# A change to a kernel

A Trainium2 kernel in raw Bass. Each change is traced through the code before it is run; then its result is given, and at the end why.

## The inputs

From the reference program:

~~~python
D_MODEL = 1024
BATCH = 1
SEQ = 256
DEPTH = 2
CHUNK = 64
N_MIXERS = 2
N_SB_LAYERS = (DEPTH + 1) // 2
N_RG_LAYERS = DEPTH // 2
SB_HEADS = 16
SB_HEAD_DIM = D_MODEL // SB_HEADS
Q_BLOCK = 128
RG_WIDTH = D_MODEL
RG_BLOCKS = 16
RG_BLOCK_DIM = RG_WIDTH // RG_BLOCKS
RG_CONV = 4
RG_C = 8.0
D_FF = 4 * D_MODEL
EPS = 1e-6
DEPTH_2 = 1
N_META = 16
CONV_CH = 512
CONV_KERNEL = 31
RWKV_WIDTH = 512
RWKV_HEAD = 64
RWKV_HEADS = RWKV_WIDTH // RWKV_HEAD
RANK_W = 64
RANK_A = 64
RANK_G = 128
N_BRANCH = 2
SHIFT_TOTAL = 3 * RWKV_WIDTH + RANK_W + RANK_A + RANK_G
IN_SPLITS = [CONV_CH, 2 * CONV_CH, 2 * CONV_CH + SHIFT_TOTAL]
IN_TOTAL = 2 * CONV_CH + SHIFT_TOTAL + N_BRANCH * D_MODEL
RWKV_SPLITS = [RWKV_WIDTH, 2 * RWKV_WIDTH, 3 * RWKV_WIDTH, 3 * RWKV_WIDTH + RANK_W, 3 * RWKV_WIDTH + RANK_W + RANK_A]
PEER_HEADS = 8
PEER_NKEYS = 128
PEER_EXPERTS = PEER_NKEYS * PEER_NKEYS
PEER_DHALF = 128
PEER_TOPK = 16
TOK_BLOCK = 256
RMS_EPS = 1e-6
LN_EPS = 1e-5
GN_EPS = 64e-5
def setup_inputs(seed=0):
    out = dict(first_inputs(seed))
    for name, value in second_inputs(seed + 1).items():
        if name != "x":
            out[name + "_2"] = value
    return out
def setup_inputs(seed=0):
    import zlib
    import numpy as np
    out = dict(_drawn_inputs(seed))
    spreads = {}
    factors = {'rg_conv_b': 2.675,
     'rg_b_a': 53.542,
     'rg_b_x': 25.585,
     'g_mix_2': 3.629,
     'conv_b_2': 28.884,
     'conv_ln_g_2': 40.568,
     'conv_ln_b_2': 43.136,
     'w_up_2': 6.665,
     'k_k_2': 18.789,
     'k_a_2': 3.194,
     'gn_g_2': 49.368,
     'gn_b_2': 47.184,
     'g_ffn_2': 25.792,
     'g_final_2': 31.603}
    for name, (base, spread) in spreads.items():
        noise = np.random.default_rng([zlib.crc32(name.encode()), seed]).standard_normal(out[name].shape)
        drawn = base * np.exp(spread * noise) if base else spread * noise
        out[name] = __import__('jax').numpy.asarray(drawn.astype(out[name].dtype))
    for name, factor in factors.items():
        out[name] = (out[name] * factor).astype(out[name].dtype)
    return out
~~~

## The kernel

This version passes the check below. Parts that the changes do not touch are left out, as marked.

~~~python
import math
import concourse.bass as bass
from concourse import mybir
from contextlib import ExitStack
F32 = mybir.dt.float32
F32R = mybir.dt.float32r
U32 = mybir.dt.uint32
ALU = mybir.AluOpType
ACT = mybir.ActivationFunctionType
AX = mybir.AxisListType
P = 128
D = 1024
KT = D // P
SEQ = 256
META = 16
TOK = META + SEQ
FF = 4 * D
HEADS = 16
HD = 64
CONV = 4
CK = 31
RW = 512
RT = RW // P
RH = RW // HD
CH = 64
NCH = 5
WT = NCH * CH
PADC = CH - META
ZT = 14
# ... lines 30 to 33 left out
EPS, LN_EPS, GN_EPS = 1e-6, 1e-5, 64e-5
DECAY = -math.exp(-0.5)
LEVELS = 6
RING = 4
SLOT = 2048
BANKS = 8
# ... lines 40 to 42 left out
BSEL = 32
LAG = 2
DIAGS = 8
UNITS = 4
# ... lines 47 to 53 stand in the diff
    for _name in "qk":
        QKV += [(_name, 2 * _s, 0), (_name, 2 * _s + 1, 0)]
QKV_SLOTS = []
# ... lines 57 to 67 left out
class Plan:
    def __init__(self):
        self.n, self.at, self.uses = 0, {}, [0] * BANKS
    def add(self, name, bank=None):
        b = self.n % BANKS if bank is None else bank
        self.n += 1
        self.at[name] = (self.n, b, self.uses[b])
        self.uses[b] += 1
    def mark(self, name):
        self.n += 1
        self.at[name] = (self.n, None, None)
    def loop(self, name, rounds, banks, more=0):
        self.at[name] = (self.n, list(banks), [self.uses[b] for b in banks])
        self.n += rounds * len(banks) * (1 + more)
        for b in banks:
# ... lines 83 to 94 stand in the diff
                plan.add(f"{name}{m}", 5 + turn % 3)
                turn += 1
            elif half == 0:
                plan.mark(f"v{m}_half")
# ... lines 99 to 145 left out
    for tt in range(3):
        for s in range(3):
            plan.add(f"nat{s}_{tt}")
    for tt in range(3):
# ... lines 150 to 153 left out
        for tt in range(3):
            plan.add(f"Y{lv}_{tt}")
        for tt in range(3):
# ... lines 157 to 159 left out
    for tt in range(3):
# ... lines 161 to 230 left out
for _name, _count in (("qkv", 12), ("wo", 4), ("up0", 16), ("down0", 16), ("rg_in", 8), ("rg_o", 4),
                      ("up1", 16), ("down1", 16), ("w_rwkv", 7), ("w_conv", 4), ("w_gate0", 4), ("w_gate", 4),
                      ("rwkv_out", 2), ("conv_out", 2), ("wo2", 4), ("w_q", 8)):
    SLOTS[_name] = _at
# ... lines 235 to 241 stand in the diff
    _end = min([_t for _t in SLOTS.values() if _t > _s], default=N_SLOTS)
    UNIT[_name] = len(UNITS_OF)
    for _j in range(_s, _s if _name in ("w_gate0", "w_q") else _end):
        _kind = ("wide" if _name in ("rwkv_out", "conv_out") else
                 "rows" if _name == "qkv" and QKV_SLOTS[_j][0] == 2 else "columns")
        UNITS_OF += [(_j, 0, _kind), (_j, 1, _kind)]
N_UNITS = len(UNITS_OF)
assert all(UNIT[f"up{_l}"] % 8 == 0 and SLOTS[f"up{_l}"] % RING == 0 for _l in range(2))
# ... lines 250 to 276 left out
    for n, (s, _, _) in enumerate(UNITS_OF):
        rel[s] = (True, n + 1)
    return rel
def build(nc, x, norm_mix, norm_mlp, mlp_w1, mlp_w2, sb_w_qkv, sb_w_o, rg_w_in, rg_conv_w,
# ... lines 281 to 285 left out
    with ctx:
        def sb(name, shape, dt=F32):
            return ctx.enter_context(nc.sbuf_tensor(name, shape, dt))
        def sem(name):
            return ctx.enter_context(nc.semaphore(name))
        plan = make_plan()
        release = make_release(plan)
        used_at = make_used_at(plan)
        bank = [ctx.enter_context(nc.psum_tensor(f"bank{b}", [P, 512], F32)) for b in range(BANKS)]
        wring = sb("wring", [P, RING, SLOT])
        xT = sb("xT", [P, KT, TOK])
        sq = sb("sq", [P, KT, TOK])
        hT = sq
        with ExitStack() as stack:
            h_hl = [stack.enter_context(nc.sbuf_tensor(f"h_{part}", [P, KT, TOK], F32R)) for part in ("high", "low")]
        h_raw = sb("h_raw", [P, 2 * KT * TOK])
        rs = sb("rs", [P, WT])
        rtmp = sb("rtmp", [P, WT])
        par = sb("par", [P, 320])
# ... lines 305 to 316 left out
        eye = sb("eye", [P, CH])
        lvl = sb("lvl", [P, 2 * LEVELS, CH])
        reset = sb("reset", [P, WT])
        updown = sb("updown", [P, RW])
        gup = sb("gup", [P, RW])
        lamc = sb("lamc", [P, 5, KT])
        omka = sb("omka", [P, RT])
# ... lines 324 to 329 stand in the diff
            with ExitStack() as stack:
                for t in tensors:
                    if isinstance(t, int):
                        stack.enter_context(nc.sbuf_tensor(f"gap{at}_{t}", [P, t - at], F32))
                        at = t
# ... lines 335 to 340 left out
        (w_a, m_hl), _ = overlay(("w_a", UNITS, KT * P), 10240, ("m", KT, SEQ))
        (u_hl,), SPLIT_END = overlay(2 * UNITS * KT * P, ("u", FF // P, SEQ))
        (y1_hl, y0_hl, w_d, w_c), _ = overlay(("y1", RT, SEQ), 3256, ("y0", RT, SEQ), SPLIT_D, ("w_d", UNITS, KT * P), SPLIT_C,
                                      ("w_c", UNITS, KT * P))
        ARENA = 29990
        arena = sb("arena", [P, ARENA])
        def area(at, *shape):
            size = math.prod(shape)
            assert at + size <= ARENA, (at, shape)
            flat = arena[:, at:at + size]
            if len(shape) == 1:
                return flat
            if len(shape) == 2:
                return flat.rearrange("p (a b) -> p a b", b=shape[1])
            return flat.rearrange("p (a b c) -> p a b c", b=shape[1], c=shape[2])
# ... lines 356 to 361 stand in the diff
        xg = area(20480, KT, SEQ)
        gate = area(8192, KT, SEQ)
        xraw = area(10240, KT, SEQ + CONV - 1)
# ... lines 365 to 367 left out
        U, gg, bonus = area(0, RT, CK - 1 + TOK), area(1208, RT, SEQ), area(2232, RT, SEQ)
# ... lines 369 to 408 left out
        def grow(j):
# ... lines 410 to 413 left out
            if j < 13:
                return h_raw[:, (j - 9) * D:(j - 8) * D]
            if j < 21:
                s = SLOTS["w_q"] + 4 + (j - 13) // 2
                return wring[:, s % RING, ((j - 13) % 2) * D:((j - 13) % 2 + 1) * D]
            t = (sq if j < 23 else xT)[:].rearrange("p k n -> p (k n)")
# ... lines 420 to 427 stand in the diff
        x_ready, sq_ready, mean_ready, rs_ready, h_ready = map(sem, (
            "x_ready", "sq_ready", "mean_ready", "rs_ready", "h_ready"))
        lnz_ready, sp_ready, cum_done, w_ready, o_done = map(sem, (
            "lnz_ready", "sp_ready", "cum_done", "w_ready", "o_done"))
        relu_ready, u_whole, u_high, u_low = map(sem, ("relu_ready", "u_whole", "u_high", "u_low"))
        h_whole, h_high, w_high, w_split, gate_high, y_high, y_split, mix_high = map(sem, (
            "h_whole", "h_high", "w_high", "w_split", "gate_high", "y_high", "y_split", "mix_high"))
        mix_split, gab_ready = sem("mix_split"), sem("gab_ready")
        lam_ready, xc_ready, ri_ready, at_ready, m_ready, mroot_ready, y_ready = map(sem, (
            "lam_ready", "xc_ready", "ri_ready", "at_ready", "m_ready", "mroot_ready", "y_ready"))
        zf_ready, kks_ready, lw_ready, kkn_ready, ksq_ready, lp_ready, p_ready, rk_ready, kb_ready = map(sem, (
            "zf_ready", "kks_ready", "lw_ready", "kkn_ready", "ksq_ready", "lp_ready", "p_ready",
            "rk_ready", "kb_ready"))
        mt_ready, yc_ready, st_ready, owk_ready, osq_ready = map(sem, (
            "mt_ready", "yc_ready", "st_ready", "owk_ready", "osq_ready"))
        cy_ready, csq_ready, cin_ready, cin_sig, yb_in, mix_ready = map(sem, (
            "cy_ready", "csq_ready", "cin_ready", "cin_sig", "yb_in", "mix_ready"))
        io_ready, eidx_ready, gsel_ready, gsel_exp = map(sem, (
            "io_ready", "eidx_ready", "gsel_ready", "gsel_exp"))
        row_loaded = [sem(f"row_loaded{j}") for j in range(GR)]
        slot_free = [sem(f"slot_free{j}") for j in range(GR)]
        slot_seen, dots_ready, gelu_ready, coef_ready, diag_ready = map(sem, (
            "slot_seen", "dots_ready", "gelu_ready", "coef_ready", "diag_ready"))
        y_ready2, fsum_ready, fin_ready, out_written = map(sem, (
# ... lines 452 to 454 left out
        real = slice(META, TOK)
        block = ctx.enter_context(nc.Block())
        def wait_group(eng, name):
            n, b, _ = plan.at[name]
            eng.wait_ge(group_done, n)
            return bank[b]
        def free(name):
            return bank_free[plan.at[name][1]]
# ... lines 463 to 477 left out
        def _(sp_):
            def load(s, src, kt, cols):
                if s >= RING:
                    is_split, n = release[s - RING]
                    sp_.wait_ge(w_split if is_split else group_done, n)
                dst = wring[:, s % RING, 0:kt * cols].rearrange("p (k n) -> p k n", n=cols)
                sp_.dma_start(dst, src).then_inc(w_loaded[s % RING], 16)
# ... lines 485 to 488 left out
            def load_mlp(layer):
# ... lines 490 to 494 left out
                with sp_.Fori(0, 3, 1) as i:
                    for j in range(RING):
                        sp_.wait_ge(w_split, i * (2 * RING) + (n0 + 2 * (j + 1)))
                        sp_.dma_start(wring[:, (s0 + j) % RING, :].rearrange("p (k n) -> p k n", n=256),
                                      up[:, :, bass.ds(i * RING + (RING + j), 1), :].rearrange("p k r n -> p k (r n)")
                                      ).then_inc(w_loaded[(s0 + j) % RING], 16)
                with sp_.Fori(0, 4, 1) as i:
                    for j in range(RING):
# ... lines 503 to 511 stand in the diff
            sp_.dma_start(keyT, sub_keys[0].rearrange("h c n d -> n (h c) d")).then_inc(keys_loaded, 16)
            load_mlp(0)
            for j in range(8):
                c0 = (D if j < 4 else 0) + 256 * (j % 4)
                load(SLOTS["rg_in"] + j, rg_w_in[0].rearrange("(k p) n -> p k n", p=P)[:, :, c0:c0 + 256], KT, 256)
# ... lines 517 to 528 left out
            for tt in range(2):
                sp_.wait_ge(fin_ready, tt + 1)
                sp_.dma_start(out[0, tt * P:(tt + 1) * P, :], yacc[tt]).then_inc(out_written, 16)
            sp_.wait_ge(out_written, 32)
        @block.gpsimd
        def _(pool):
            chain = [0]
            def link(ins):
                chain[0] += 1
                ins.then_inc(pool_chain, 1)
                pool.wait_ge(pool_chain, chain[0])
            g = nc.gpsimd
            def keep(t, pattern, base, mult, fill=0.0):
                link(g.affine_select(out=t, in_=t, compare_op=ALU.is_ge, fill=fill, base=base,
                                     pattern=pattern, channel_multiplier=mult))
# ... lines 544 to 549 stand in the diff
            keep(neg_tri[:], [[-1, P]], 0, 1)
            link(g.memset(attn_mask[:], 1.0))
# ... lines 552 to 565 stand in the diff
            keep(hs, [[HD, 2], [0, HD]], HD - 1, -1)
            link(g.tensor_scalar(head_mean[:], head_sum[:], 1.0 / HD, None, ALU.mult))
            def diagonal(dst, make):
# ... lines 569 to 571 left out
            def tri(step, base, mult):
# ... lines 573 to 596 left out
                diagonal(lvl[:, LEVELS + lv, :], block_st)
            link(g.memset(reset[:], 1.0))
            link(g.memset(reset[:].rearrange("p (c j) -> p c j", j=CH)[:, :, 0:1], 0.0))
# ... lines 600 to 605 stand in the diff
                wv = w[0].rearrange("(k two) i j -> two i k j", two=2)
                for half in range(2):
                    pool.dma_start(bd[half * HD:(half + 1) * HD, s_, :, half * HD:(half + 1) * HD],
                                   wv[half]).then_inc(bd_loaded, 16)
# ... lines 610 to 633 left out
        def _(act):
            chain = [0]
            a = nc.scalar
            def link(ins):
# ... lines 638 to 657 stand in the diff
                    s = UNITS_OF[n][0]
                    act.wait_ge(w_loaded[s % RING], 16 * (s // RING + 1))
                    if n >= UNITS and n not in (range(UNIT["w_gate"], UNIT["w_gate"] + UNITS)):
                        act.wait_ge(group_done, used_at[n - UNITS])
                    a.activation(unit(n, 0), raw_unit(n), ACT.Copy).then_inc(w_high, 1)
                split[0] += count
            def mlp(layer):
                n0, banks, used = plan.at[f"up{layer}"]
                hidden = FF // P
                for j in range(hidden):
                    act.wait_ge(group_done, n0 + j + 1)
# ... lines 669 to 671 left out
                    a.activation(t, bank[banks[b]][:, 0:SEQ], ACT.Relu).then_inc(bank_free[banks[b]], 1)
                    act.wait_ge(bank_free[banks[b]], used[b] + j // BANKS + 1)
                    act.sem_inc(relu_ready, 1)
                    a.activation(u_hl[0][:, j, :], t, ACT.Square).then_inc(u_high, 1)
                    split_high()
                split_high(MLP_UNITS - hidden - UNITS)
# ... lines 678 to 684 stand in the diff
                    if units:
                        split_high()
                    act.wait_ge(x_ready, KT * j + kt + 1)
                    a.activation(sq[:, kt, c], xT[:, kt, c], ACT.Square).then_inc(sq_ready, 1)
                    if whole == 1:
                        high(kt)
# ... lines 691 to 715 stand in the diff
                        act.wait_ge(sp_ready, h - AHEAD + 1)
                    t = lnz[:, h % AHEAD, :]
                    link(a.activation(t, pb[:, 0:384], ACT.Abs))
                    link(a.activation(t, t, ACT.Exp, scale=-1.0))
                    a.activation(t, t, ACT.Ln, bias=1.0).then_inc(lnz_ready, 1)
                for h in heads_at(step - CUM_LAG):
# ... lines 722 to 728 left out
                    a.activation(wexp[:, h % AHEAD, :], bank[plan.at[f"z{h}"][1]][:, 0:384],
                                 ACT.Exp).then_inc(free(f"z{h}"), 1)
# ... lines 731 to 734 left out
            wait_out(act, "par")
# ... lines 736 to 738 left out
            a.activation(lamc[:, 2, :], lamc[:, 1, :], ACT.Ln, bias=1.0).then_inc(lam_ready, 1)
            norm(2, whole=2, after=UNITS)
            def sigmoids(m):
                pb = wait_group(act, f"ri{m}")
                a.activation(rS[:, m, :], pb[:, 0:SEQ], ACT.Sigmoid,
                             bias=par[:, 10 * KT + m:10 * KT + m + 1]).then_inc(ri_ready, 1)
                a.activation(iS[:, m, :], pb[:, SEQ:2 * SEQ], ACT.Sigmoid,
                             bias=par[:, 11 * KT + m:11 * KT + m + 1]).then_inc(free(f"ri{m}"), 1)
            act.wait_ge(xc_ready, 1)
            for m in range(KT):
                pb = wait_group(act, f"rg{m}")
                a.activation(xraw[:, m, CONV - 1:], pb[:, 0:SEQ], ACT.Copy).then_inc(free(f"rg{m}"), 1)
# ... lines 751 to 761 left out
            for m in range(KT):
                a.activation(tS[:, m, :], rS[:, m, :], ACT.Tanh, scale=lamc[:, 3, m:m + 1]).then_inc(at_ready, 1)
# ... lines 764 to 766 left out
            for m, h4 in enumerate(halves):
                a.activation(mS[:, h4], tS[:, h4], ACT.Ln, bias=eps[:, 2:3]).then_inc(at_ready, 1)
                a.activation(tS[:, h4], tS[:, h4], ACT.Ln, bias=1.0).then_inc(at_ready, 1)
                split_high()
            for m in range(KT):
                a.activation(aS[:, m, :], rS[:, m, :], ACT.Exp, scale=lamc[:, 4, m:m + 1]).then_inc(at_ready, 1)
            for m, h4 in enumerate(halves):
                act.wait_ge(m_ready, m + 1)
                a.activation(mS[:, h4], mS[:, h4], ACT.Exp, scale=0.5).then_inc(mroot_ready, 1)
# ... lines 776 to 780 left out
            for m in range(2):
                act.wait_ge(y_ready, m + 1)
                h4 = slice(4 * m, 4 * m + 4)
                a.activation(m_hl[0][:, h4, :], gate[:, h4, :], ACT.Copy).then_inc(gate_high, 1)
# ... lines 785 to 789 left out
            for m in range(ZT):
                pb = wait_group(act, f"zr{m}")
                split_high()
                a.activation(zr[:, m, 1:], pb[:, 0:TOK], ACT.Copy).then_inc(free(f"zr{m}"), 1)
# ... lines 794 to 796 left out
            for m in range(RT):
                pb = wait_group(act, f"wp{m}")
                a.activation(ld[:, m, :], pb[:, 0:WT], ACT.Sigmoid,
                             bias=par[:, 268 + m:269 + m]).then_inc(free(f"wp{m}"), 1)
            for m in range(RT):
                pb = wait_group(act, f"ap{m}")
                a.activation(aa[:, m, :], pb[:, 0:WT], ACT.Sigmoid,
                             bias=par[:, 272 + m:273 + m]).then_inc(free(f"ap{m}"), 1)
            for m in range(RT):
                pb = wait_group(act, f"gp{m}")
                a.activation(gg[:, m, :], pb[:, 0:SEQ], ACT.Copy).then_inc(free(f"gp{m}"), 1)
# ... lines 808 to 813 left out
            a.activation(ld, ld, ACT.Exp).then_inc(p_ready, 1)
            for m in range(RT):
                pb = wait_group(act, f"val{m}")
                split_high()
                a.activation(val[:, m, :], pb[:, 0:TOK], ACT.Copy).then_inc(free(f"val{m}"), 1)
            for m in range(RT):
                pb = wait_group(act, f"cg{m}")
                a.activation(cg[:, m, :], pb[:, 0:TOK], ACT.Sigmoid).then_inc(free(f"cg{m}"), 1)
# ... lines 822 to 827 left out
            for tt in range(3):
                n = CH if tt == 0 else P
                for s_ in range(3):
                    pb = wait_group(act, f"nat{s_}_{tt}")
                    a.activation(nat[s_][0:n, tt, :], pb[0:n, :], ACT.Copy,
                                 scale=-1.0 if s_ == 2 else 1.0).then_inc(free(f"nat{s_}_{tt}"), 1)
# ... lines 834 to 924 left out
            act.dma_start(gfin, g_final.partition_broadcast(P)).then_inc(gfin_loaded, 16)
            def exponents(b):
                act.wait_ge(gsel_ready, b + 2)
                g3 = gsel[:, b // 4, BSEL * (b % 4):BSEL * (b % 4 + 1)]
                a.activation(g3, g3, ACT.Exp, scale=rtok[:, 2 + b // 4:3 + b // 4]).then_inc(gsel_exp, 1)
            exponents(0)
            exponents(1)
            for b in range(BLOCKS):
                tt, c0 = b // 4, BSEL * (b % 4)
                act.wait_ge(dots_ready, b + 1)
                a.activation(coef[:, tt, c0:c0 + BSEL], dots[:, tt, c0:c0 + BSEL], ACT.Gelu,
                             scale=rtok[:, 2 + tt:3 + tt]).then_inc(gelu_ready, 1)
                act.wait_ge(coef_ready, b + 1)
                for r in range(BSEL):
                    if b == 4 and r in (0, 12):
                        finish(0, r // 12)
                    if on_pe(b, r):
# ... lines 942 to 945 left out
                        a.activation(diag[:, n % DIAGS, :], ident[:], ACT.Copy,
                                     scale=coef[:, tt, c0 + r:c0 + r + 1]).then_inc(diag_ready, 1)
# ... lines 948 to 952 left out
        def _(dve):
            chain = [0]
            v = nc.vector
            def link(ins):
                chain[0] += 1
                ins.then_inc(dve_chain, 1)
                dve.wait_ge(dve_chain, chain[0])
            def mark(ins):
                chain[0] += 1
                ins.then_inc(dve_chain, 1)
            def settle():
                dve.wait_ge(dve_chain, chain[0])
# ... lines 965 to 968 left out
            def norm(j, gain=None, dst=hT):
                c = norm_cols(j)
                n = c.stop - c.start
                pb = wait_group(dve, f"ms{j}")
                link(v.tensor_scalar(rtmp[:, 0:n], pb[:, 0:n], EPS, None, ALU.add))
                link(v.reciprocal(rtmp[:, 0:n], rtmp[:, 0:n]))
                dve.sem_inc(free(f"ms{j}"), 1)
                dve.sem_inc(mean_ready, 1)
                if gain is None:
                    return
                dve.wait_ge(rs_ready, RS_AT[j])
                for kt in range(KT):
                    ins = v.scalar_tensor_tensor(dst[:, kt, c], xT[:, kt, c], pc(gain, kt), rs[:, 0:n],
                                                 ALU.mult, ALU.mult)
                    ins.then_inc(h_whole if dst is hT else x_ready, 1)
                    if dst is hT and kt >= 2:
                        low(j, hT[:, :, c], [kt - 2])
                if dst is hT:
                    low(j, hT[:, :, c], [KT - 2, KT - 1])
            split = [0]
            def split_low(count=1):
                for n in range(split[0], split[0] + count):
                    dve.wait_ge(w_high, n + 1)
                    v.tensor_tensor(unit(n, 1), raw_unit(n), unit(n, 0).bitcast(F32),
                                    ALU.subtract).then_inc(w_split, 1)
                split[0] += count
            def low(j, whole, kts=range(KT)):
                for kt in kts:
                    dve.wait_ge(h_high, KT * H_AT[j] + kt + 1)
                    v.tensor_tensor(h_hl[1][:, kt, norm_cols(j)], whole[:, kt, :],
                                    h_hl[0][:, kt, norm_cols(j)].bitcast(F32), ALU.subtract).then_inc(h_ready, 1)
            def residual(names, mlp_norm=None, units=0, gain=None):
                for kt, name in enumerate(names):
# ... lines 1002 to 1004 left out
                    dve.sem_inc(x_ready, 1)
                    if gain is not None:
                        v.tensor_scalar(hT[:, kt, real], xT[:, kt, real], pc(gain, kt), None,
                                        ALU.mult).then_inc(h_whole, 1)
                    if kt < units:
                        split_low()
                    if mlp_norm is not None:
                        v.tensor_scalar(xg[:, kt, :], xT[:, kt, real], pc((mlp_norm + 3) // 2, kt), None,
                                        ALU.mult).then_inc(h_whole, 1)
                        if kt:
                            low(mlp_norm, xg, [kt - 1])
                        if kt < KT - 1:
                            split_low()
# ... lines 1018 to 1044 stand in the diff
                        pb = wait_group(dve, f"o{q}")
                        high, low_ = (t[:, q, :] for t in m_hl)
                        link(v.tensor_copy(high, pb[:, 0:SEQ]))
                        v.tensor_tensor(low_, pb[:, 0:SEQ], high.bitcast(F32), ALU.subtract).then_inc(free(f"o{q}"), 1)
                if 1 <= step <= len(QKV):
                    split_low()
                for h in heads_at(step):
# ... lines 1052 to 1064 left out
            def mlp(layer):
                hidden = FF // P
                dve.wait_ge(consts_built, 3)
                for j in range(hidden):
# ... lines 1069 to 1073 left out
                    v.tensor_tensor(u_hl[1][:, j, :], u_, u_hl[0][:, j, :].bitcast(F32),
                                    ALU.subtract).then_inc(u_low, 1)
# ... lines 1076 to 1078 left out
                for k in range(hidden):
                    if k < hidden - UNITS:
                        split_low()
                    if k % 8 >= 6:
                        j, i = 2 * (k // 8 % 2) + k % 2, k // 16
                        dve.wait_ge(group_done, n0 + k + 1)
# ... lines 1085 to 1088 left out
                        v.tensor_tensor(xs, xs, y_, ALU.add).then_inc(x_ready, 1)
                dve.wait_ge(x_ready, KT * (3 + 2 * layer))
# ... lines 1091 to 1098 left out
            v.memset(xraw[:, :, 0:CONV - 1], 0.0).then_inc(xc_ready, 1)
# ... lines 1100 to 1135 left out
            for m in range(2):
                h4 = slice(4 * m, 4 * m + 4)
                dve.wait_ge(gate_high, m + 1)
                v.tensor_tensor(m_hl[1][:, h4], gate[:, h4], m_hl[0][:, h4].bitcast(F32),
                                ALU.subtract).then_inc(y_split, 1)
# ... lines 1141 to 1457 left out
            def share(b):
                tt, c0 = b // 4, BSEL * (b % 4)
# ... lines 1460 to 1477 left out
            def finish(tt, part):
# ... lines 1479 to 1492 left out
                else:
                    dve.wait_ge(fsum_ready, 2 * tt + 2)
                    dve.wait_ge(gfin_loaded, 16)
# ... lines 1496 to 1523 left out
        def _(pe):
            mm = nc.tensor.matmul
            def open_bank(name):
                _, b, used = plan.at[name]
                if used:
                    pe.wait_ge(bank_free[b], used)
                return bank[b]
# ... lines 1531 to 1550 stand in the diff
                for kt in range(KT):
                    pe.wait_ge(sq_ready, KT * j + kt + 1)
                    last = mm(pb[:, 0:c.stop - c.start], mean_d[:], sq[:, kt, c], start=kt == 0, stop=kt == KT - 1)
                last.then_inc(group_done, 1)
            def slot(s, cols=256):
                pe.wait_ge(w_loaded[s % RING], 16 * (s // RING + 1))
                return wring[:, s % RING, :].rearrange("p (k n) -> p k n", n=cols)
# ... lines 1558 to 1564 left out
            def project(names, phase, moving, ready=None, first=0):
                for g_, name in enumerate(names):
# ... lines 1567 to 1578 left out
                    last.then_inc(group_done, 1)
            def h_real(kt):
                return [h[:, kt, real] for h in h_hl]
            def h_all(kt):
                return [h[:, kt, :] for h in h_hl]
            def m_all(kt):
# ... lines 1585 to 1591 stand in the diff
                ch = slice(HD * (h % 2), HD * (h % 2 + 1))
                mm(pb[:, 0:256], kT[ch, h // 2, 0:P], qT[ch, h // 2, :], start=True, stop=True)
                mm(pb[:, 256:384], kT[ch, h // 2, P:2 * P], qT[ch, h // 2, P:2 * P], start=False, stop=True,
                   skip_group_check=True).then_inc(group_done, 1)
            def stick_sums(h):
                pe.wait_ge(sp_ready, h + 1)
                pb = bank[plan.at[f"z{h}"][1]]
# ... lines 1599 to 1603 left out
            def stick_out(h):
# ... lines 1605 to 1612 left out
                last.then_inc(group_done if h % 2 else o_done, 1)
            def v_half(j, half, n):
                w = split_unit(n)
                for tt in range(2):
                    pb = bank[plan.at[f"v{j}_{tt}"][1]] if half else open_bank(f"v{j}_{tt}")
                    for k in range(4):
# ... lines 1619 to 1621 left out
                        last = products(pb[:, 0:256], [h[:, kt, META + tt * P:META + (tt + 1) * P] for h in h_hl],
                                        [t[:, k, :] for t in w], kt == 0, kt == KT - 1)
                    if half:
                        last.then_inc(group_done, 1)
# ... lines 1626 to 1631 stand in the diff
                        v_half(m, half, UNIT["qkv"] + step)
                    else:
                        project([f"{name}{m}"], "qkv", h_real, first=step)
                for h in heads_at(step):
                    stick_scores(h)
                for h in heads_at(step - CUM_LAG):
# ... lines 1638 to 1642 left out
            def mlp(layer):
# ... lines 1644 to 1648 left out
                with pe.Fori(0, 4, 1) as i:
                    for j in range(BANKS):
                        pe.wait_ge(w_split, i * 8 + (split0 + j + 1))
                        pe.wait_ge(bank_free[banks[j]], i + used[j])
                        for kt in range(KT):
                            if j == 0:
                                pe.wait_ge(h_ready, KT * H_AT[1 + 2 * layer] + kt + 1)
                            last = mlp_products(bank[banks[j]][:, 0:SEQ], j, [h[:, :, real] for h in h_hl], kt,
                                                kt == 0, kt == KT - 1)
                        last.then_inc(group_done, 1)
                norm(1 + 2 * layer)
                n0, banks, used = plan.at[f"down{layer}"]
                with pe.Fori(0, 2, 1) as i:
                    for half in range(2):
# ... lines 1663 to 1665 left out
                        for q in range(4):
                            for j in range(2):
# ... lines 1668 to 1675 left out
                                last.then_inc(group_done, 1)
            mlp(0)
            norm(2)
            pe.wait_ge(keys_loaded, 16)
            for m in range(4):
# ... lines 1681 to 1683 left out
                last.then_inc(group_done, 1)
            def gate_inputs(m):
                pe.wait_ge(bd_loaded, 64)
# ... lines 1687 to 1689 left out
                mm(pb[:, SEQ:2 * SEQ], bd[:, 1, m, :], xc[:, m, :], start=True, stop=True).then_inc(group_done, 1)
# ... lines 1691 to 1698 left out
            project([f"zr{m}" for m in range(ZT)], "w_rwkv", h_all, ready=h_wait(5))
            def one(name, lhsT, rhs):
                pb = open_bank(name)
                mm(pb[:, 0:rhs.shape[-1]], lhsT, rhs, start=True, stop=True).then_inc(group_done, 1)
            pe.wait_ge(consts_built, 3)
# ... lines 1704 to 1706 left out
            pe.wait_ge(updown_loaded, 48)
# ... lines 1708 to 1718 left out
            def whole_gate(m, kts=range(KT)):
# ... lines 1720 to 1724 left out
                if kts[-1] == KT - 1:
                    last.then_inc(group_done, 1)
# ... lines 1727 to 1729 left out
            for tt in range(3):
                n = CH if tt == 0 else P
                c0 = 0 if tt == 0 else CH + (tt - 1) * P
# ... lines 1733 to 1780 left out
            for c in range(NCH):
# ... lines 1782 to 1785 left out
                if c:
                    pe.wait_ge(st_ready, c)
                    for par_ in range(2):
# ... lines 1789 to 1792 left out
                        last.then_inc(group_done, 1)
# ... lines 1794 to 1798 left out
                    last.then_inc(group_done, 1)
# ... lines 1800 to 1811 left out
                last.then_inc(group_done, 1)
# ... lines 1813 to 1822 left out
                last.then_inc(group_done, 1)
                if c:
# ... lines 1825 to 1827 left out
                    last.then_inc(group_done, 1)
# ... lines 1829 to 1837 left out
            def channel_mean(name, src, ready):
# ... lines 1839 to 1842 left out
                last.then_inc(group_done, 1)
# ... lines 1844 to 1852 left out
            def scores(tt, h0, heads=2):
# ... lines 1854 to 1859 left out
                last.then_inc(group_done, 1)
            def natural(name, src, tt):
                for m in range(2):
                    pb = open_bank(f"{name}{tt}_{m}")
                    for j in range(4):
                        last = transposed(pb[:, j * P:(j + 1) * P],
                                          src[:, 4 * m + j, META + tt * P:META + (tt + 1) * P], P)
                    last.then_inc(group_done, 1)
            def whole_query(j):
                w = slot(SLOTS["w_q"] + j // 2)
# ... lines 1870 to 1876 stand in the diff
            for j in range(2 * PH):
                whole_query(j)
                if j == 1:
# ... lines 1880 to 1932 left out
~~~

## The check

Each version is built for the chip and then run in the instruction-level simulator with its race detector on. The run must end, and the outputs must be finite and agree with the reference within bounds. A version can fail by a data race, a semaphore race, a deadlock, NaN or inf, wrong values, a read of memory that it has not written, or a refusal by the build. The simulator fills memory that was never written with NaN and refuses most reads of bytes that still belong to an earlier tile.

## Change 1, to the kernel above

~~~diff
--- before.py
+++ after.py
@@ -47,7 +47,7 @@
 MLP_UNITS = 2 * 2 * FF // 256
 NEG = -3.0e38
 TINY = 1e-30
-N_ROW_DMAS = 27
+N_ROW_DMAS = 26
 QKV = []
 for _s in range(4):
     QKV += [("v", _s, 0), ("v", _s, 1)]
@@ -83,12 +83,15 @@
             self.uses[b] += rounds
 def make_plan():
     plan = Plan()
-    for kt in range(KT):
-        plan.add(f"xT{kt}")
-    plan.add("par")
-    plan.add("ms0")
+    plan.add("g0", 5)
+    for j in range(KT // 2):
+        plan.add(f"xT{j}", j)
     turn = 0
     for step in range(STEPS):
+        if step == 2:
+            plan.add("ms0", 3)
+        if step == 6:
+            plan.add("par", 4)
         if step < len(QKV):
             name, m, half = QKV[step]
             if name != "v":
@@ -235,7 +238,8 @@
     _at += _count
 N_SLOTS = _at
 RS_AT = {0: 1, 2: 2, 4: 3, 5: 4, "gn": 5, "ln": 6}
-H_AT = {0: 0, 1: 1, 2: 2, 3: 3, 5: 4, 6: 5}
+H_AT = {0: 0, 1: 1, 2: 2, 3: 3, 5: 4}
+WHOLE_AT = {1: 0, 2: 1, 3: 2, 5: 3, 6: 4}
 UNIT = {}
 UNITS_OF = []
 for _name, _s in SLOTS.items():
@@ -324,6 +328,7 @@
         pend = sb("pend", [P, RT, NCH])
         eps = sb("eps", [P, 4])
         rtok = sb("rtok", [P, 4])
+        g0 = sb("g0", [P, KT])
         SPLIT_C, SPLIT_D = 17568, 6840
         def overlay(*tensors):
             made, at = [], 0
@@ -356,6 +361,7 @@
         xnat, metanat, rows = area(8192, 2, D), area(10240, D), area(11264, 3, P)
         qT, kT, V = area(14336, KT, SEQ), area(16384, KT, SEQ), area(18432, 2, D)
         lnz, sp, wexp = (area(20480 + 384 * AHEAD * j, AHEAD, 384) for j in range(3))
+        lnz_flat = area(20480, D)
         mtmp = area(27942 - P, P)
         utmp = area(SPLIT_END, 4, SEQ)
         squ = area(SPLIT_END + 4 * SEQ, 4, SEQ)
@@ -420,8 +426,10 @@
             return t[:, ((j - 21) % 2) * D:((j - 21) % 2 + 1) * D]
         consts_built, pool_chain, act_chain, dve_chain = map(sem, (
             "consts_built", "pool_chain", "act_chain", "dve_chain"))
-        x_loaded, rows_loaded, bd_loaded, updown_loaded, gfin_loaded, keys_loaded = map(sem, (
-            "x_loaded", "rows_loaded", "bd_loaded", "updown_loaded", "gfin_loaded", "keys_loaded"))
+        rows_loaded, bd_loaded, updown_loaded, gfin_loaded, keys_loaded = map(sem, (
+            "rows_loaded", "bd_loaded", "updown_loaded", "gfin_loaded", "keys_loaded"))
+        x_loaded, g0_loaded, meta_loaded = [sem(f"x_loaded{j}") for j in range(2)], sem("g0_loaded"), sem("meta_loaded")
+        g0_ready = sem("g0_ready")
         w_loaded = [sem(f"w_loaded{j}") for j in range(RING)]
         group_done = sem("group_done")
         bank_free = [sem(f"bank_free{b}") for b in range(BANKS)]
@@ -503,9 +511,28 @@
                         sp_.wait_ge(w_split, i * (2 * RING) + (n0 + 3 * 2 * RING + 2 * (j + 1)))
                         sp_.dma_start(wring[:, (s0 + j) % RING, :].rearrange("p (k n) -> p k n", n=256),
                                       down[j][:, :, i, :]).then_inc(w_loaded[(s0 + j) % RING], 16)
-            sp_.dma_start(xnat, x[0].rearrange("(t p) n -> p t n", p=P)).then_inc(x_loaded, 16)
-            sp_.dma_start(metanat[0:META, :], meta_tokens).then_inc(x_loaded, 16)
+            for j in range(2):
+                cols = slice(512 * j, 512 * (j + 1))
+                sp_.dma_start(xnat[:, :, cols], x[0].rearrange("(t p) n -> p t n", p=P)[:, :, cols]).then_inc(x_loaded[j], 16)
+            def row(t, at, v, r):
+                sp_.dma_start(rows[at:at + r, t, :], v.rearrange("(r p) -> r p", p=P)).then_inc(rows_loaded, 16)
+            def load_rows():
+                sp_.dma_start(metanat[0:META, :], meta_tokens).then_inc(meta_loaded, 16)
+                for v, src in enumerate((norm_mix[1], norm_mlp[0], norm_mlp[1], norm_final)):
+                    row(0, (v + 1) * KT, src, KT)
+                for v in range(CONV):
+                    row(0, (5 + v) * KT, rg_conv_w[0, v], KT)
+                for v, src in enumerate((rg_conv_b[0], rg_b_a[0], rg_b_x[0], rg_lambda[0], g_mix[0], g_ffn[0])):
+                    row(0, (9 + v) * KT, src, KT)
+                sp_.dma_start(rows[0:CK * RT, 1, :],
+                              conv_w[0].rearrange("t (r p) -> (t r) p", p=P)).then_inc(rows_loaded, 16)
+                for v, src in enumerate((conv_b[0], conv_ln_g[0], conv_ln_b[0], w0[0], a0[0], k_k[0], k_a[0],
+                                         r_k[0].rearrange("h n -> (h n)"), gn_g[0], gn_b[0])):
+                    row(2, v * RT, src, RT)
+                row(2, 10 * RT, mu_shift[0], ZT)
             for j, (which, s) in enumerate(QKV_SLOTS):
+                if j == RING:
+                    load_rows()
                 c0 = D * which + 256 * s
                 load(SLOTS["qkv"] + j, sb_w_qkv[0].rearrange("(k p) n -> p k n", p=P)[:, :, c0:c0 + 256], KT, 256)
             load_columns("wo", sb_w_o[0], 0, 4)
@@ -544,6 +571,8 @@
             link(g.memset(ident[:], 0.0))
             link(g.affine_select(out=ident[:], in_=ident[:], compare_op=ALU.not_equal, fill=1.0, base=0,
                                  pattern=[[-1, P]], channel_multiplier=1))
+            for j, value in enumerate((GN_EPS, LN_EPS, TINY, EPS)):
+                link(g.memset(eps[:, j:j + 1], value))
             g.memset(mean_d[:], 1.0 / D).then_inc(consts_built, 1)
             link(g.memset(neg_one[:], -1.0))
             link(g.memset(neg_tri[:], -1.0))
@@ -552,14 +581,7 @@
             for c in (0, 2):
                 keep(attn_mask[:, c * P:(c + 1) * P], [[1, P]], -1, -1)
             pool.sem_inc(consts_built, 1)
-            pool.dma_start(updown[0:64, :], w_up[0]).then_inc(updown_loaded, 16)
-            pool.dma_start(updown[64:128, :], a_up[0]).then_inc(updown_loaded, 16)
-            pool.dma_start(gup[:], g_up[0]).then_inc(updown_loaded, 16)
             link(g.memset(mean_c[:], 1.0 / RW))
-            link(g.memset(eps[:, 0:1], GN_EPS))
-            link(g.memset(eps[:, 1:2], LN_EPS))
-            link(g.memset(eps[:, 2:3], TINY))
-            link(g.memset(eps[:, 3:4], EPS))
             link(g.memset(head_sum[:], 1.0))
             hs = head_sum[:].rearrange("p (b j) -> p b j", j=HD)
             keep(hs, [[-HD, 2], [0, HD]], 0, 1)
@@ -600,6 +622,9 @@
             g.iota(io16[:], [[1, TOPK]], base=0, channel_multiplier=0,
                    allow_small_or_imprecise_dtypes=True).then_inc(io_ready, 1)
             pool.sem_inc(consts_built, 1)
+            pool.dma_start(updown[0:64, :], w_up[0]).then_inc(updown_loaded, 16)
+            pool.dma_start(updown[64:128, :], a_up[0]).then_inc(updown_loaded, 16)
+            pool.dma_start(gup[:], g_up[0]).then_inc(updown_loaded, 16)
             pool.wait_ge(x_ready, 3 * KT)
             link(g.memset(bd, 0.0))
             for s_, w in ((0, rg_w_a), (1, rg_w_x)):
@@ -638,20 +663,8 @@
                 chain[0] += 1
                 ins.then_inc(act_chain, 1)
                 act.wait_ge(act_chain, chain[0])
-            def row(t, at, v, r):
-                act.dma_start(rows[at:at + r, t, :], v.rearrange("(r p) -> r p", p=P)).then_inc(rows_loaded, 16)
-            for v, src in enumerate((norm_mix[0], norm_mix[1], norm_mlp[0], norm_mlp[1], norm_final)):
-                row(0, v * KT, src, KT)
-            for v in range(CONV):
-                row(0, (5 + v) * KT, rg_conv_w[0, v], KT)
-            for v, src in enumerate((rg_conv_b[0], rg_b_a[0], rg_b_x[0], rg_lambda[0], g_mix[0], g_ffn[0])):
-                row(0, (9 + v) * KT, src, KT)
-            act.dma_start(rows[0:CK * RT, 1, :],
-                          conv_w[0].rearrange("t (r p) -> (t r) p", p=P)).then_inc(rows_loaded, 16)
-            for v, src in enumerate((conv_b[0], conv_ln_g[0], conv_ln_b[0], w0[0], a0[0], k_k[0], k_a[0],
-                                     r_k[0].rearrange("h n -> (h n)"), gn_g[0], gn_b[0])):
-                row(2, v * RT, src, RT)
-            row(2, 10 * RT, mu_shift[0], ZT)
+            act.dma_start(rows[0:KT, 0, :], norm_mix[0].rearrange("(r p) -> r p", p=P)).then_inc(g0_loaded, 16)
+            a.preload_act_table_set("natural_log_exp_and_others")
             split = [0]
             def split_high(count=1):
                 for n in range(split[0], split[0] + count):
@@ -678,7 +691,7 @@
             def norm(j, whole=0, units=False, after=0):
                 c = norm_cols(j)
                 def high(kt):
-                    act.wait_ge(h_whole, KT * H_AT[j] + kt + 1)
+                    act.wait_ge(h_whole, KT * WHOLE_AT[j] + kt + 1)
                     a.activation(h_hl[0][:, kt, c], xg[:, kt, :] if whole == 1 else hT[:, kt, c],
                                  ACT.Copy).then_inc(h_high, 1)
                 for kt in range(KT):
@@ -691,25 +704,43 @@
                 split_high(after)
                 if whole == 1:
                     return
-                act.wait_ge(mean_ready, j + 1)
+                act.wait_ge(mean_ready, j)
                 n = c.stop - c.start
                 a.activation(rs[:, 0:n], rtmp[:, 0:n], ACT.Sqrt).then_inc(rs_ready, 1)
                 if whole == 2:
                     for kt in range(KT):
                         high(kt)
-            split_high(UNITS)
-            norm(0, whole=2)
-            a.preload_act_table_set("natural_log_exp_and_others")
+            act.wait_ge(g0_ready, 1)
+            for j in range(KT // 2):
+                pb = wait_group(act, f"xT{j}")
+                for kt in (2 * j, 2 * j + 1):
+                    a.activation(h_hl[0][:, kt, real], pb[:, SEQ * (kt % 2):SEQ * (kt % 2 + 1)], ACT.Copy,
+                                 scale=g0[:, kt:kt + 1]).then_inc(h_high, 1)
+                if j % 2:
+                    split_high()
+            for kt in range(KT):
+                act.wait_ge(x_ready, kt + 1)
+                a.activation(sq[:, kt, real], xT[:, kt, real], ACT.Square).then_inc(sq_ready, 1)
+            act.wait_ge(consts_built, 1)
+            for j in range(2):
+                act.wait_ge(x_loaded[j], 16)
+            for tt in range(2):
+                link(a.activation(lnz_flat, xnat[:, tt], ACT.Square, accum_out=rtok[:, tt:tt + 1]))
+                split_high()
+            link(a.activation(rtok[:, 0:2], rtok[:, 0:2], ACT.Ln, scale=1.0 / D, bias=eps[:, 3:4]))
+            link(a.activation(rtok[:, 2:4], rtok[:, 0:2], ACT.Exp, scale=-0.5))
             for step in range(STEPS):
                 name, m, half = QKV[step] if step < len(QKV) else ("", 0, 0)
-                if name == "q":
-                    pb = wait_group(act, f"q{m}")
-                    a.activation(qT[:, m, :], pb[:, 0:SEQ], ACT.Copy, scale=HD ** -0.5).then_inc(free(f"q{m}"), 1)
+                if step == 2:
+                    pb = wait_group(act, "ms0")
+                    link(a.activation(rtmp[:, 0:SEQ], pb[:, 0:SEQ], ACT.Ln, bias=eps[:, 3:4]))
+                    act.sem_inc(free("ms0"), 1)
+                    a.activation(rs[:, 0:SEQ], rtmp[:, 0:SEQ], ACT.Exp, scale=-0.5).then_inc(rs_ready, 1)
                 if name == "v" and half:
                     for tt in range(2):
                         pb = wait_group(act, f"v{m}_{tt}")
-                        a.activation(V[:, tt, 256 * m:256 * (m + 1)], pb[:, 0:256],
-                                     ACT.Copy).then_inc(free(f"v{m}_{tt}"), 1)
+                        a.activation(V[:, tt, 256 * m:256 * (m + 1)], pb[:, 0:256], ACT.Copy,
+                                     scale=rtok[:, 2 + tt:3 + tt]).then_inc(free(f"v{m}_{tt}"), 1)
                 for h in heads_at(step):
                     pb = wait_group(act, f"z{h}")
                     if h >= AHEAD:
@@ -1018,27 +1049,47 @@
                 if mlp_norm is not None:
                     low(mlp_norm, xg, [KT - 1])
                     split_low()
-            split_low(UNITS)
-            for kt in range(KT):
-                pb = wait_group(dve, f"xT{kt}")
-                link(v.tensor_copy(xT[:, kt, :], pb[:, 0:TOK]))
-                dve.sem_inc(free(f"xT{kt}"), 1)
-                dve.sem_inc(x_ready, 1)
-            pb = wait_group(dve, "par")
-            mark(v.tensor_copy(par[:, 0:15 * KT], pb[:, 0:15 * KT]))
-            mark(v.tensor_copy(par[:, 128:128 + CK * RT], pb[:, 128:128 + CK * RT]))
-            mark(v.tensor_copy(par[:, 256:256 + 10 * RT + ZT], pb[:, 256:256 + 10 * RT + ZT]))
-            settle()
-            dve.sem_inc(free("par"), 1)
-            norm(0, 0)
+            pb = wait_group(dve, "g0")
+            link(v.tensor_copy(g0[:], pb[:, 0:KT]))
+            dve.sem_inc(free("g0"), 1)
+            dve.sem_inc(g0_ready, 1)
+            for j in range(KT // 2):
+                pb = wait_group(dve, f"xT{j}")
+                for kt in (2 * j, 2 * j + 1):
+                    dve.wait_ge(h_high, kt + 1)
+                    v.scalar_tensor_tensor(h_hl[1][:, kt, real], pb[:, SEQ * (kt % 2):SEQ * (kt % 2 + 1)],
+                                           g0[:, kt:kt + 1], h_hl[0][:, kt, real].bitcast(F32),
+                                           ALU.mult, ALU.subtract).then_inc(h_ready, 1)
+                if j % 2:
+                    split_low()
+            for j in range(KT // 2):
+                dve.wait_ge(h_ready, 2 * j + 2)
+                link(v.tensor_copy(xT[:, 2 * j:2 * j + 2, real],
+                                   bank[plan.at[f"xT{j}"][1]][:, :].rearrange("p (k n) -> p k n", n=SEQ)))
+                dve.sem_inc(free(f"xT{j}"), 1)
+                dve.sem_inc(x_ready, 2)
+            split_low(2)
             diagonals = attn_mask[:].rearrange("p (b n) -> p b n", n=P)[:, 0:3:2, :]
             for step in range(STEPS + 1):
                 name, m, half = QKV[step] if step < len(QKV) else ("", 0, 0)
                 if step == Z_AT[0]:
                     dve.wait_ge(consts_built, 2)
+                if name == "q":
+                    pb = wait_group(dve, f"q{m}")
+                    dve.wait_ge(rs_ready, RS_AT[0])
+                    v.scalar_tensor_tensor(qT[:, m, :], pb[:, 0:SEQ], HD ** -0.5, rs[:, 0:SEQ],
+                                           ALU.mult, ALU.mult).then_inc(free(f"q{m}"), 1)
                 if name == "k":
                     pb = wait_group(dve, f"k{m}")
-                    v.tensor_copy(kT[:, m, :], pb[:, 0:SEQ]).then_inc(free(f"k{m}"), 1)
+                    v.tensor_tensor(kT[:, m, :], pb[:, 0:SEQ], rs[:, 0:SEQ], ALU.mult).then_inc(free(f"k{m}"), 1)
+                if step == 6:
+                    pb = wait_group(dve, "par")
+                    mark(v.tensor_copy(par[:, KT:15 * KT], pb[:, KT:15 * KT]))
+                    mark(v.tensor_copy(par[:, 128:128 + CK * RT], pb[:, 128:128 + CK * RT]))
+                    mark(v.tensor_copy(par[:, 256:256 + 10 * RT + ZT], pb[:, 256:256 + 10 * RT + ZT]))
+                    mark(v.tensor_copy(xT[:, :, 0:META], pb[:, 320:448].rearrange("p (k n) -> p k n", n=META)))
+                    settle()
+                    dve.sem_inc(free("par"), 1)
                 for h in heads_at(step - OUT_LAG - 1):
                     if h % 2:
                         q = h // 2
@@ -1531,20 +1582,29 @@
             def transposed(dst, src, n):
                 return nc.tensor.transpose(dst, src, ident[0:n, 0:n])
             pe.wait_ge(consts_built, 1)
-            pe.wait_ge(x_loaded, 32)
-            for kt in range(KT):
-                pb = open_bank(f"xT{kt}")
-                cols = slice(kt * P, (kt + 1) * P)
-                transposed(pb[:, 0:META], metanat[0:META, cols], META)
-                for tt in range(2):
-                    last = transposed(pb[:, META + tt * P:META + (tt + 1) * P], xnat[:, tt, cols], P)
+            pe.wait_ge(g0_loaded, 16)
+            pb = open_bank("g0")
+            transposed(pb[:, 0:KT], rows[0:KT, 0, :], KT).then_inc(group_done, 1)
+            for j in range(KT // 2):
+                pb = open_bank(f"xT{j}")
+                if j % 2 == 0:
+                    pe.wait_ge(x_loaded[j // 2], 16)
+                for kt in (2 * j, 2 * j + 1):
+                    for tt in range(2):
+                        c0 = SEQ * (kt % 2) + tt * P
+                        last = transposed(pb[:, c0:c0 + P], xnat[:, tt, kt * P:(kt + 1) * P], P)
                 last.then_inc(group_done, 1)
-            pe.wait_ge(rows_loaded, 16 * N_ROW_DMAS)
-            pb = open_bank("par")
-            transposed(pb[:, 0:15 * KT], rows[0:15 * KT, 0, :], 15 * KT)
-            transposed(pb[:, 128:128 + CK * RT], rows[0:CK * RT, 1, :], CK * RT)
-            transposed(pb[:, 256:256 + 10 * RT + ZT], rows[0:10 * RT + ZT, 2, :],
-                       10 * RT + ZT).then_inc(group_done, 1)
+            def parameters():
+                pe.wait_ge(rows_loaded, 16 * N_ROW_DMAS)
+                pe.wait_ge(meta_loaded, 16)
+                pb = open_bank("par")
+                transposed(pb[:, 0:15 * KT], rows[0:15 * KT, 0, :], 15 * KT)
+                transposed(pb[:, 128:128 + CK * RT], rows[0:CK * RT, 1, :], CK * RT)
+                transposed(pb[:, 256:256 + 10 * RT + ZT], rows[0:10 * RT + ZT, 2, :], 10 * RT + ZT)
+                for kt in range(KT):
+                    last = transposed(pb[:, 320 + META * kt:320 + META * (kt + 1)],
+                                      metanat[0:META, kt * P:(kt + 1) * P], META)
+                last.then_inc(group_done, 1)
             def norm(j):
                 c = norm_cols(j)
                 pb = open_bank(f"ms{j}")
@@ -1585,7 +1645,6 @@
                 return [m[:, kt, :] for m in m_hl]
             def h_wait(j):
                 return lambda kt: (h_ready, KT * H_AT[j] + kt + 1)
-            norm(0)
             def stick_scores(h):
                 wait_out(pe, f"q{h // 2}", f"k{h // 2}")
                 pb = open_bank(f"z{h}")
@@ -1626,6 +1685,10 @@
                 if half == 0:
                     last.then_inc(group_done, 1)
             for step in range(STEPS):
+                if step == 2:
+                    norm(0)
+                if step == 6:
+                    parameters()
                 if step < len(QKV):
                     name, m, half = QKV[step]
                     if name == "v":
@@ -1870,7 +1933,7 @@
                 pb = open_bank(f"pq{j}")
                 for kt in range(KT):
                     if j == 0:
-                        pe.wait_ge(h_whole, KT * H_AT[6] + kt + 1)
+                        pe.wait_ge(h_whole, KT * WHOLE_AT[6] + kt + 1)
                     last = mm(pb[:, 0:SEQ], w[:, kt, P * (j % 2):P * (j % 2 + 1)], hT[:, kt, real],
                               start=kt == 0, stop=kt == KT - 1)
                 last.then_inc(group_done, 1)
~~~

### Trace

1. Hunks in order.
 - `N_ROW_DMAS` goes 27 to 26.
 - The plan gets `g0` (bank 5), `xT0..3` (banks 0..3), `ms0` (bank 3, step 2) and `par` (bank 4, step 6).
 - `H_AT` loses key 6, and `WHOLE_AT` is new.
 - New names are the `g0` buffer, `lnz_flat`, and the semaphores `x_loaded[0..1]`, `g0_loaded`, `meta_loaded` and `g0_ready`.
 - SP loads x in two column halves and loads the rows after four weight slots.
 - Pool builds `eps` earlier and issues the `updown` DMAs later.
 - ACT writes `h_hl[0]` from PSUM, squares into `sq`, builds `rtok`, and makes `rs` by Ln and Exp.
 - DVE writes `h_hl[1]`, `xT`, scaled `qT` and `kT`, and `par`.
 - PE does the new transposes, and `norm(0)` and `parameters()` move into the step loop.

2. Row count. `load_rows` issues 4 norms, 4 conv rows, 6 more, one `conv_w`, 10 of the third group and `mu_shift`: 26. `rows_loaded` reaches 416, which is `16 * N_ROW_DMAS`. Rows 0..7 of `rows[:, 0]` come from the ACT DMA, on which PE waits through `g0_loaded` before its first transpose. All 120 rows read by `parameters` are therefore written. Metanat has its own `meta_loaded`.

3. Does PE issue in plan order? The plan gives g0=1, xT0=2, ..., xT3=5, then the steps. PE issues g0, the four xT groups, and in the loop `norm(0)` before q0 at step 2 and `parameters()` before v1 at step 6. Each of these groups increments `group_done` once, at its last matmul. The orders match.

4. Can the start deadlock? SP issues x and four slots without any wait. PE needs `consts_built` 1, `g0_loaded` and `x_loaded[0]` (kt 0..3), then `x_loaded[1]` at j=2 (kt 4..7). DVE copies g0 and raises `g0_ready`. ACT waits for that, then xT0, and raises `h_high` to 1 and 2. DVE waits for 1 and 2, and then both run one unit split after j=1. Last trip j=3: `h_high` 7 and 8, second split.
 DVE's copies raise `x_ready` to 2, 4, 6, 8, which ACT's squares wait on. Splits total 2 + 2 on both engines, equal to the removed `UNITS`. The last two on DVE wait for `w_high`, which ACT raises in the `tt` loop without needing DVE again. No cycle.

5. At j=0 ACT signals `h_high` 1 after columns 0:256 of bank 0, then reads 256:512. DVE's `dve.wait_ge(h_high, kt + 1)` lets it read 0:256 meanwhile. Does anything order those two reads? No printed wait does. The Trainium skill's PSUM page says that ScalarE and VectorE on one bank and quadrant collide on silicon, two reads included. The bytes are disjoint and both accesses are reads, so memory contents do not depend on order. Whether the simulator's detector counts read against read is not shown. This remains a genuine open risk under B.

6. Bank release. DVE frees xT j only after its own `h_ready` 2j+2, which itself followed ACT's `h_high` 2j+2, and after the linked copy. Both engines are then finished with the bank. `ms0` reopens bank 3 after that count. The banks of v and z are in left-out lines; `par` in bank 4 is freed by DVE at step 6 ahead of that step's heads. No conflict is visible.

7. Step 2. PE needs `sq_ready` 8, raised by ACT before its step loop. ACT's `wait_group(act, "ms0")` feeds Ln, linked, then frees the bank and raises `rs_ready` to 1. DVE waits `rs_ready` for `RS_AT[0]` = 1 at q0; the k products come later on the same queue. ACT wrote `sq` in `real` only; `norm_cols` is left out. With `n` up to TOK it would make PE read unwritten META columns of `sq`. QKV reads `h_real`, and the new ACT lines read 0:SEQ of the bank, which agree with a `real` slice; the defining line is not printed.

8. Arithmetic. `h_hl` now holds x·g without the norm. q and k have tokens on the free axis, so `rs` multiplies per column. V has tokens on partitions, and `scale=rtok[:, 2 + tt:3 + tt]` is per token. `rtok` is exp(-0.5·ln(sum/1024 + EPS)), and `rs` is the same from mean squares. q keeps HD ** -0.5. DVE's instructions take one PSUM tensor each, as that page requires.

9. `eps` column 3 is read by ACT. The memsets are linked before mean_d's `consts_built` increment, and ACT waits for 1. `lnz_flat` covers 20480..21504, in the lnz area and possibly sp; the ACT links finish before any later head raises `lnz_ready`, so DVE's later use follows.

10. Counts of other norms. Without norm 0, DVE raises `mean_ready` to 1 at norm 1, so j for norm j is right. `h_whole` gets eight from each of 1, 2, 3, 5, 6, giving `WHOLE_AT` 0..4. `h_high` and `h_ready` still get norm 0's eight, so `H_AT` 0..4 holds. A left-out use of `H_AT[6]` cannot be excluded, but the printed reader was changed.

11. Metanat and rows now live until step 6, at 10240..11648, under `m_hl`. DVE's first `o` write follows its `wait_group(dve, "par")`: that evacuation stands earlier even in the same step. PE's reads are then complete. xnat at 8192..10240 is read late by ACT, and the next printed ACT writer there, `u_hl`, is in ACT's later `mlp`.

12. `par`'s pieces are columns 0:120, 128:252, 256:310 and 320:448, inside 512. DVE copies KT:15·KT and the META columns of `xT`, then settles. Later readers of those `xT` columns wait on `x_ready` values that DVE raises afterwards. Column block 0:KT of `par` served only the removed `norm(0, 0)` among printed lines.

13. Weighing. Counts, banks, lifetimes and arithmetic agree. The riskiest new access is the paired ACT and DVE read of one xT bank in step 5; `dve.wait_ge(h_high, kt + 1)` orders the SBUF operand but not those two bank reads. Since no bytes are written there, the likelier forecast is a pass, with B next and G through `norm_cols` after it.

Verdict before the run: it passes the check (chance of passing: 59 in 100).

### Result

The version failed with a data race.

~~~text
PsumBankConflict: PSUM bank conflict (core 0): DVE READ(bank0) and the earlier Activation READ(bank0) both use PSUM bank 0, partitions 0-31, and nothing orders them: the earlier instruction is Activation instruction #3 and engine DVE is only synchronized with Activation instructions through #2.
Prior Instruction I-3172 : ACT Activation out=[dt.float32r@h_high_set+288:[[2176, 128], [1, 256]]] in=[dt.float32@bank0_set+256:[[512, 128], [1, 256]], 0, dt.float32@g0_set+1:[[8, 128], [1, 1]], 0] func=ActivationFunctionType.Copy  update:S[h_high]++1
Current Instruction I-5427 : DVE TensorScalarPtr wait:S[h_high]>=1 out=[dt.float32r@h_low_set+16:[[2176, 128], [1, 256]]] in=[dt.float32@bank0_set:[[512, 128], [1, 256]], dt.float32@g0_set:[[8, 128], [1, 1]], dt.float32@h_high_set+16:[[2176, 128], [1, 256]]] op0=AluOpType.mult reverse0=False op1=AluOpType.subtract reverse1=False apply_transpose=False is_tensor_scalar_addr=False is_scalar_tensor_tensor=True is_tensor_tensor_scan=False negate_second_output=False  update:S[h_ready]++1
~~~

## Trying a fix

Step 5 found this. Its two reads are the message's: ACT's I-3172 on bank0 columns 256:512 and DVE's I-5427 on 0:256. `S[h_high]>=1` synchronizes DVE only through Activation instruction #2, not #3. DVE must wait for `2 * j + 2`.

~~~diff
--- before.py
+++ after.py
@@ -1057,5 +1057,5 @@
                 pb = wait_group(dve, f"xT{j}")
                 for kt in (2 * j, 2 * j + 1):
-                    dve.wait_ge(h_high, kt + 1)
+                    dve.wait_ge(h_high, 2 * j + 2)
                     v.scalar_tensor_tensor(h_hl[1][:, kt, real], pb[:, SEQ * (kt % 2):SEQ * (kt % 2 + 1)],
                                            g0[:, kt:kt + 1], h_hl[0][:, kt, real].bitcast(F32),
~~~

With the count 2j+2, both ACT reads of bank j are complete before DVE first reads it, in all four trips. ACT's pair of copies and its split wait for no DVE increment beyond `g0_ready`, so no cycle appears, and no count changes. What remains is a fault the first stop hid: the left-out `norm_cols`, the banks of v and z, or reused arena ranges. A pass is more likely than not. Chance of passing: 72 in 100.

The patched version passed the check.

The run confirms that waiting for both ACT reads of a bank clears the conflict, and that no hidden fault fails the check; the patched version was not run on a chip. The patch cures the fault. It gives up the overlap of DVE's first-half read with ACT's second-half read in each xT bank. The wait is repeated for the second `kt`, which is harmless. No other place to mend shows in the printed lines.

## Why change 1 failed

The rule goes by bank and 32-partition quadrant, not by bytes or by whether anything is written. It comes from the Trainium skill's PSUM page, which measured ScalarE and VectorE reads of disjoint columns raising `PSUM_COLLISION` and returning wrong data. A chip would be harmed too if the reads overlap. Before the change DVE alone read the xT banks; ACT took its operands from SBUF. This kernel on a chip: not run.

The trace in hindsight. Step 5 found the exact pair but left it as an "open risk", because the detector's treatment of two reads was not shown. It also argued that reads leave memory contents unchanged. For the chip, the page that the step itself cites settles the matter: colliding readers mostly get wrong data. For the check, the result shows that two unordered reads of one bank are reported as a bank conflict. Step 13 repeated the argument with "no bytes are written there" and forecast a pass.

Step 6 said "No conflict is visible", which holds for the bank's release; the reads inside the loop are step 5's subject. Step 4's counts stand. Step 7's worry about `norm_cols` has no support in the result: the patched version passed with norm 0 unchanged.

To carry over. When two engines access one PSUM bank in the same 32-partition quadrant, reads included, check that waits order every access of one against every access of the other, in one direction or the other. A wait for the first half's count does not order the other engine's later access to the second half of the bank. Disjoint columns and read-only access give no protection.
